# A change to a kernel

A Trainium2 kernel in raw Bass. Each change is traced through the code before it is run; then its result is given, and at the end why.

## The inputs

From the reference program:

~~~python
D_MODEL = 1024
BATCH = 1
SEQ = 256
DEPTH = 1
CHUNK = 64
CONV_DIM = D_MODEL
CONV_WIDTH = 31
GLA_HEADS = 4
GLA_DK = D_MODEL // 2
GLA_DV = D_MODEL
GLA_HK = GLA_DK // GLA_HEADS
GLA_HV = GLA_DV // GLA_HEADS
GATE_RANK = 16
GATE_TAU = 16.0
N_GROUPS = 8
EXPERTS_PER_GROUP = 8
N_EXPERTS = N_GROUPS * EXPERTS_PER_GROUP
TOP_K = 2
D_EXPERT = D_MODEL // 2
MOE_BLOCK = 128
LN_EPS = 1e-5
RMS_EPS = 1e-6
DEEPNORM_ALPHA = (2.0 * DEPTH) ** 0.25
DEEPNORM_BETA = (8.0 * DEPTH) ** -0.25
IN_SPLITS = (CONV_DIM, CONV_DIM, GLA_DK, GLA_DK, GLA_DV, GLA_DV, GATE_RANK, D_MODEL, D_MODEL)
D_IN_PROJ = sum(IN_SPLITS)
N_BRANCH = 4
BRANCH_W = D_MODEL // N_BRANCH
NEG_BIG = -1e30
LOG_FLOOR = 1e-30
HG_HEADS = 4
HG_DK = 128
HG_DV = BRANCH_W // HG_HEADS
POOL_WINDOWS = (2, 4, 8, 16)
POOL_GROUP = BRANCH_W // len(POOL_WINDOWS)
SA_HEADS = 4
SA_DH = BRANCH_W // SA_HEADS
IDX_HEADS = 8
IDX_DH = 64
TOPK_MAX = 256
Q_BLOCK = 128
N_MEM = 256
MEM_HEADS = 4
N_IN = sum(SPLIT_SIZES)
def setup_inputs(seed=0):
    out = dict(first_inputs(seed))
    for name, value in second_inputs(seed + 1).items():
        if name != "x":
            out[name + "_2"] = value
    return out
def setup_inputs(seed=0):
    import zlib
    import numpy as np
    out = dict(_drawn_inputs(seed))
    spreads = {}
    factors = {'b_in': 2.784,
     'conv_b': 3.034,
     'conv_ln_b': 4.501,
     'b_conv_out': 3.788,
     'b_gate_up': 2.757,
     'gla_norm_g': 2.8,
     'b_router_group': 5.668,
     'b_router_expert': 5.751,
     'norm_mem_2': 4.41}
    for name, (base, spread) in spreads.items():
        noise = np.random.default_rng([zlib.crc32(name.encode()), seed]).standard_normal(out[name].shape)
        drawn = base * np.exp(spread * noise) if base else spread * noise
        out[name] = __import__('jax').numpy.asarray(drawn.astype(out[name].dtype))
    for name, factor in factors.items():
        out[name] = (out[name] * factor).astype(out[name].dtype)
    return out
~~~

## The kernel

This version passes the check below. Parts that the changes do not touch are left out, as marked.

~~~python
from contextlib import ExitStack
import numpy as np
import concourse.bass as bass
from concourse import mybir
F32 = mybir.dt.float32
F32R = mybir.dt.float32r
I32 = mybir.dt.int32
ALU = mybir.AluOpType
ACT = mybir.ActivationFunctionType
AX = mybir.AxisListType.X
P = 128
T = 256
TT = T // P
D = 1024
DT = D // P
# ... lines 16 to 21 left out
NG, EPG, NE = 8, 8, 64
# ... lines 23 to 41 left out
ALPHA1 = 2.0 ** 0.25
# ... lines 43 to 47 left out
VEC_SIZES = dict(b_a=8, b_g=8, b_q=4, b_r=8, b_f=1, b_ga=8, b_gb=8, conv_w=8 * CW, conv_b=8, cln_g=8,
                 cln_b=8, b_co=8, gla_g=8, lb=4,
                 hg_g=2, pool_s=2, n_mem=8, n_mix_pre=8)
GAINS = ("b_out", "ln1_g", "ln1_b", "ln2_g", "ln2_b", "n_mix_post", "n_ffn_pre", "n_ffn_post")
STAT_SIZES = dict(bn=4 * 6, mean_var=4, sd=2, rstd=2, squares=4, part=2)
ROW_SIZES = dict(b_k=512, b_v=1024, b_rt=NG + NE)
CONST_SIZES = dict(ident=P, after=P, before=P, ones=P, j1024=P, j256=P, j64=P, chunk_of=2,
                   slot_iota=SLOTS, ln_eps=1, rms_eps=1, rounds=ROUNDS)
# ... lines 56 to 68 left out
CON2, NCON2 = columns(CONST2_SIZES)
def constants():
# ... lines 71 to 78 left out
    put("j1024", 1.0 / D)
# ... lines 80 to 85 left out
    put("rms_eps", RMS_EPS)
    d = np.zeros((P, NCON2), np.float32)
# ... lines 88 to 113 left out
    def wait_full(self, eng, group):
        b, n = self.place[group]
        eng.wait_ge(self.full[b], n)
        return b
# ... lines 118 to 122 left out
class Ring:
    def __init__(self, sem, name, slabs, slots, first=0):
# ... lines 125 to 137 left out
    def load(self, sp, banks, slab, dst, src):
        self.wait_free(sp, banks, slab)
        sp.dma_start(dst, src).then_inc(self.landed[self.slot(slab)], 16)
# ... lines 141 to 147 left out
    def done(self, ins, sem):
        ins.then_inc(sem, 1)
        self.count[sem.name] = self.count.get(sem.name, 0) + 1
        self.eng.wait_ge(sem, self.count[sem.name])
# ... lines 152 to 154 left out
SLABS1 = ["a0", "g0", "a1", "g1", "k", "v0", "v1", "q", "r0", "r1", "ga0", "ga1", "gb0", "gb1",
          "go0", "go1", "co0", "co1", "wo0", "wo1"]
SLABS2 = (["mem", "z0", "z1", "z2", "z3", "z4", "z5", "gate1_0", "gate1_1", "gate3_0", "gate3_1", "br13",
# ... lines 158 to 161 left out
class Chip:
    def __init__(self, nc, ctx, d):
# ... lines 164 to 166 left out
        with nc.sbuf_tensor("shared", [P, SHARED_COLS], F32) as self.shared:
            pass
        self.parts_of = sb("parts", SHARED_COLS, F32R)
# ... lines 170 to 179 left out
        self.banks1 = self.banks2 = Banks(self.sem, "bank")
        self.ring1 = Ring(self.sem, "ring1", SLABS1, RING2, first=RING1_FIRST)
        self.ring2 = Ring(self.sem, "ring2", SLABS2, RING2, first=RING2_FIRST)
    def sem(self, name):
        if name not in self.names:
            self.names[name] = self.ctx.enter_context(self.nc.semaphore(name))
        return self.names[name]
    def line(self, name, eng):
        return self.lines.setdefault(name, Line(eng))
    def A(self, slot, cols=2048, at=0):
        if slot >= 4:
            a = (slot - 4) * 2048 + at
            return self.shared[:, a:a + cols]
        return self.arena[:, slot * 2048 + at:slot * 2048 + at + cols]
    def parts(self, slot, cols=2048, at=0):
# ... lines 195 to 201 left out
    def tiles(self, slot, n, w=T, at=0):
        return self.A(slot, n * w, at).rearrange("p (k t) -> p k t", k=n)
    def c(self, name):
        a, n = CON[name]
        return self.con[:, a:a + n]
# ... lines 207 to 209 left out
    def v(self, name, i=0, n=1):
        a = VEC[name][0] + i
        return self.vec[:, a:a + n]
# ... lines 213 to 218 left out
    def gain(self, name):
        place = dict(b_out=(self.arena, 2 * 2048 + D), ln1_g=(self.arena, 3 * 2048), ln1_b=(self.arena, 3 * 2048 + D),
# ... lines 221 to 224 left out
    def load_gain(self, sp, name):
        sp.dma_start(self.gain(name), self.d["gains"][GAINS.index(name)]).then_inc(self.sem("gains_in"), 16)
# ... lines 227 to 238 left out
    def slab(self, slot, k=DT):
        return self.ring_cols(slot * SLOT_COLS, SLOT_COLS).rearrange("p (k n) -> p k n", k=k)
def pe_group(K, pe, banks, group, weights, acts, out=(slice(0, P), slice(0, T)), bias=None):
    b = banks.take(pe, group)
    o = K.psum[out[0], b, out[1]]
    n = len(weights)
    for k in range(n):
        m = pe.matmul(o, weights[k], acts[k], start=(k == 0), stop=(k == n - 1 and bias is None))
    if bias is not None:
        m = pe.matmul(o, K.con[32:33, CON["ones"][0]:CON["ones"][0] + P], bias, start=False, stop=True)
    m.then_inc(banks.full[b], 1)
def pe_slab_tiles(K, pe, banks, ring, slab, groups, acts, first=0, last=True):
    w = K.slab(ring.wait_landed(pe, slab))
    for m, group in enumerate(groups):
        c = (first + m) * P
        pe_group(K, pe, banks, group, [w[:, k, c:c + P] for k in range(DT)], [acts[:, k, :] for k in range(DT)])
    if last:
        ring.last_group[slab] = groups[-1]
def pe_mean_by_tile(K, pe, banks, group, x, sem):
    b = banks.take(pe, group)
    for j in range(DT):
        pe.wait_ge(K.sem(sem), j + 1)
        m = pe.matmul(K.psum[:, b, 0:T], K.c("j1024"), x[:, j, :], start=(j == 0), stop=(j == DT - 1))
# ... lines 262 to 271 left out
def act_squares(K, line, out, x, wanted, sem):
    for m in range(DT):
        line.eng.wait_ge(K.sem(wanted), m + 1)
        line.done(line.eng.activation(out[:, m, :], x[:, m, :], ACT.Square), K.sem(sem))
def act_affine(K, line, out, x, gain, shift, wanted, sem):
    for m in range(DT):
        line.eng.wait_ge(K.sem(wanted), m + 1)
        line.done(line.eng.activation(out[:, m, :], x[:, m, :], ACT.Identity, bias=K.v(shift, m), scale=K.v(gain, m)),
                  K.sem(sem))
def dve_centre(K, line, banks, group, x, sem):
    b = banks.wait_full(line.eng, group)
    for m in range(DT):
# ... lines 284 to 286 left out
        else:
            line.read(ins, banks, group)
            line.eng.sem_inc(K.sem(sem), 1)
# ... lines 290 to 293 left out
def act_std(K, line, banks, group, out, eps):
    b = banks.wait_full(line.eng, group)
    line.read(line.eng.activation(out, K.psum[:, b, 0:T], ACT.Sqrt, bias=K.c(eps)), banks, group)
def dve_rstd(K, line, banks, group, out):
    banks.wait_read(line.eng, group)
    line.done(line.eng.reciprocal(out, out), K.sem("reciprocals"))
def wide(ap, n):
    p, w = ap.shape
    return ap.unsqueeze(1).to_broadcast([p, n, w])
def upad(K):
    return K.arena[:, 2048:2048 + DT * (T + PAD)].rearrange("p (k t) -> p k t", k=DT)
class InSplit:
# ... lines 306 to 309 left out
        self.K = K
# ... lines 311 to 318 left out
        slab, i = self.SLABS[n // 4], n % 4
        w = self.K.slab(self.K.ring1.wait_landed(eng, slab))
        return w[:, 2 * i:2 * i + 2, :] if slab in self.ROWS else w[:, :, i * P:(i + 1) * P]
    def wait_read(self, eng, n):
        slab, i = self.SLABS[n // 4], n % 4
        if slab not in self.ROWS:
            name = slab[:-1] if slab[-1] in "01" else slab
            self.K.banks1.wait_full(eng, f"{name}{i + (4 if slab[-1] == '1' else 0)}")
        elif i == 3:
            self.K.banks1.wait_full(eng, f"{slab}_{TT - 1}")
        else:
            eng.wait_ge(self.K.sem("rows_read"), 3 * self.ROWS.index(slab) + i + 1)
    def high(self, L, n):
# ... lines 332 to 334 left out
        L.done(L.eng.activation(self.part(n, 0), src, ACT.Copy), self.K.sem("in_high"))
# ... lines 336 to 342 left out
def block1_pe(K, pe):
    B, R, S = K.banks1, K.ring1, K.sem
    x = K.tiles(0, DT)
    tiles = lambda name, a, n: [f"{name}{m}" for m in range(a, a + n)]
# ... lines 347 to 354 left out
    for m in range(4):
        pe.wait_ge(S(f"first_in{m}"), 16)
        pe_group(K, pe, B, f"a{m}", [w[:, j, m * P:(m + 1) * P] for j in range(DT)], [x[:, j, :] for j in range(DT)])
    R.last_group["a0"] = "a3"
    split = InSplit(K)
    def slab_tiles(slab, name, a, some=range(4)):
# ... lines 361 to 369 left out
    for slab, name, a in (("g0", "g", 0), ("a1", "a", 4), ("g1", "g", 4)):
# ... lines 371 to 373 left out
    pe_group(K, pe, B, "f", [wf[:, j, :] for j in range(DT)], [x[:, j, :] for j in range(DT)],
# ... lines 375 to 395 left out
    for t in range(TT):
        pe_group(K, pe, B, f"z_{t}", [K.f_low(RANK + 1)[:, t * P:(t + 1) * P]], [K.w_gate_up()],
# ... lines 398 to 401 left out
    for t in range(TT):
        pe_group(K, pe, B, f"later_{t}", [K.c("after")], [la[:, t, :]], out=(slice(0, P), slice(0, 512)))
# ... lines 404 to 432 left out
    pe.wait_ge(S("o_squares"), 1)
    sq = K.tiles(10, DT)
    for h in range(GH):
        pe_group(K, pe, B, f"o_ms{h}", [K.c("j256")] * 2, [sq[:, 2 * h, :], sq[:, 2 * h + 1, :]])
    slab_tiles("ga0", "ga", 0, range(3, 4))
    slab_tiles("ga1", "ga", 4)
    for i in (0, 1):
        pe.drain().then_inc(S(f"moe_read{i}"), FREED)
    for s in range(2):
        pe_slab_tiles(K, pe, B, R, f"gb{s}", tiles("gb", 4 * s, 4), x)
    pe.wait_ge(S("gla_in"), 1)
    y = K.tiles(7, DT)
    pe_slab_tiles(K, pe, B, R, "go0", tiles("go", 0, 4), y)
    pe.wait_ge(S("conv_sum"), 1)
    conv, squares = K.tiles(3, DT), K.tiles(1, DT)
    pe_group(K, pe, B, "conv_mean", [K.c("j1024")] * DT, [conv[:, j, :] for j in range(DT)])
    pe_slab_tiles(K, pe, B, R, "go1", tiles("go", 4, 2), y, last=False)
# ... lines 450 to 455 stand in the diff
        pe_slab_tiles(K, pe, B, R, f"co{s}", tiles("co", 4 * s, 4), cu)
        pe.drain().then_inc(S(f"moe_read{2 + s}"), FREED)
        if s == 0:
            pe.drain().then_inc(S("moe_read4"), FREED)
    m8 = K.tiles(8, DT)
    for s in range(2):
        w = K.slab(R.wait_landed(pe, f"wo{s}"))
        for t in range(TT):
            b = B.take(pe, f"wo{t}_{s}")
            for j in range(DT):
                if s == t == 0:
                    pe.wait_ge(S("merged1"), j + 1)
                ins = pe.matmul(K.psum[:, b, :], m8[:, j, t * P:(t + 1) * P], w[:, j, :], start=(j == 0),
                                stop=(j == DT - 1))
            ins.then_inc(B.full[b], 1)
        R.last_group[f"wo{s}"] = f"wo1_{s}"
        pe.drain().then_inc(S(f"moe_read{5 + s}"), FREED)
    pe.drain().then_inc(S("moe_read7"), FREED)
# ... lines 474 to 482 stand in the diff
    sg = K.tiles(4, DT)
    def evac(group, out, func, bias=0.0, scale=1.0, rows=slice(0, P), cols=slice(0, T)):
        b = B.wait_full(act, group)
        L.read(act.activation(out, ps[rows, b, cols], func, bias=bias, scale=scale), B, group)
    split, x = InSplit(K), K.tiles(0, DT)
    act.wait_ge(S("x_in"), 16)
    for m in range(DT):
        L.done(act.activation(split.x[0][:, m, :], x[:, m, :], ACT.Copy), S("x_high"))
    act.wait_ge(S("params_in"), 80)
    k, v, q = K.tiles(5, TT, GDK, GH * T), K.tiles(6, TT, GDV), K.tiles(5, GH)
    soft = K.tiles(10, TT, GDK)
    logit = K.tiles(10, TT, GDK, TT * GDK)
    def softplus(t):
        evac(f"z_{t}", logit[:, t, :], ACT.Copy, cols=slice(0, 512))
        L.done(act.activation(soft[:, t, :], logit[:, t, :], ACT.Abs), S("soft_steps"))
        L.done(act.activation(soft[:, t, :], soft[:, t, :], ACT.Exp, scale=-1.0), S("soft_steps"))
        L.done(act.activation(soft[:, t, :], soft[:, t, :], ACT.Ln, bias=1.0), S("soft"))
    def outputs(slab, i):
        if slab in ("g0", "g1"):
            m = i + 4 * int(slab[1])
            evac(f"g{m}", sg[:, m, :], ACT.Sigmoid, bias=K.v("b_g", m))
        elif slab == "k":
# ... lines 505 to 508 left out
            if i == 3:
                for t in range(TT):
                    evac(f"k_{t}", k[:, t, :], ACT.Copy, cols=slice(0, 512))
        elif slab == "q":
            if i == 0:
                act.wait_ge(S("q_bias"), 1)
            evac(f"q{i}", q[:, i, :], ACT.Identity, bias=K.q_bias()[:, i:i + 1], scale=float(P) ** -0.5)
        elif slab in ("v0", "v1"):
# ... lines 517 to 519 left out
            if i == 3:
                for t in range(TT):
                    evac(f"v{n}_{t}", v[:, t, 512 * n:512 * n + 512], ACT.Copy, cols=slice(0, 512))
        elif slab in ("r0", "r1"):
            m = i + 4 * int(slab[1])
            evac(f"r{m}", K.tiles(7, DT)[:, m, :], ACT.Silu, bias=K.v("b_r", m))
        elif slab in ("ga0", "ga1"):
# ... lines 527 to 529 left out
    def later():
        for t in range(TT):
            evac(f"later_{t}", kdec[:, t, :], ACT.Exp, scale=1.0 / 16.0, cols=slice(0, 512))
        evac("chunk_sum", K.chunk_decay(), ACT.Exp, scale=1.0 / 16.0, cols=slice(0, GH * NC))
    for n in range(split.units + split.BUFS):
        if n < split.units:
            split.high(L, n)
        done = n - split.BUFS
        if done < 0:
            continue
        slab, i = InSplit.SLABS[done // 4], done % 4
        outputs(slab, i)
        if slab == "v1" and i == 3:
            later()
        elif slab in ("r0", "r1") and i % 2:
            c = 2 * int(slab[1]) + i // 2
            evac(f"o{c}", o[:, :, c * CHUNK:(c + 1) * CHUNK], ACT.Copy, cols=slice(0, 512))
            if c == NC - 1:
                L.done(act.activation(K.A(10), K.A(4), ACT.Square), S("o_squares"))
        elif slab == "ga0" and i == 2:
            for h in range(GH):
# ... lines 551 to 567 stand in the diff
        L.done(act.activation(K.stat("sd", t), K.stat("mean_var", 2 * t + 1), ACT.Sqrt, bias=K.c("ln_eps")), S("row_sd"))
        for half in range(2 - t):
            g = f"turn_x{t}_{half}"
# ... lines 571 to 578 stand in the diff
    u = upad(K)
    L.done(dve.memset(K.f_low(RANK + 1), 1.0), S("ones_row"))
    L.done(dve.memset(u[:, :, 0:PAD], 0.0), S("pad"))
    sg = K.tiles(4, DT)
    split, x = InSplit(K), K.tiles(0, DT)
    dve.wait_ge(S("x_in"), 16)
    for m in range(DT):
        dve.wait_ge(S("x_high"), m + 1)
        L.done(dve.tensor_tensor(split.x[1][:, m, :], x[:, m, :], split.x[0][:, m, :].bitcast(F32), ALU.subtract),
               S("x_low"))
    dve.wait_ge(S("params_in"), 80)
    L.done(dve.tensor_scalar(K.q_bias(), K.v("b_q", 0, GH), float(P) ** -0.5, None, ALU.mult), S("q_bias"))
    conv = K.tiles(3, DT)
    cw = K.v("conv_w", 0, DT * CW).rearrange("p (k w) -> p k w", k=DT)
    taps, tap, after, turn = S("taps"), [0] * DT, [0] * DT, [0]
    def some_taps(tiles, n):
        for _ in range(n):
# ... lines 596 to 628 left out
    def next_state(c):
# ... lines 630 to 645 left out
        dve.sem_inc(S("state"), 1)
    o = K.tiles(4, DT)
    def norm_head(h):
        dve_rstd(K, L, B, f"o_ms{h}", K.rstd(h))
# ... lines 650 to 654 left out
        done = n - split.BUFS
# ... lines 656 to 674 left out
    L.done(dve.tensor_tensor(K.A(7), K.A(7), K.A(4), ALU.mult), S("gla_in"))
    some_taps(range(DT), CW * DT)
    dve.wait_ge(taps, CW * DT)
    dve.sem_inc(S("conv_sum"), 1)
# ... lines 679 to 681 left out
        B.wait_read(dve, f"gb{m}")
        L.read(dve.tensor_tensor(gb[:, m, :], ps[:, b, 0:T], gb[:, m, :], ALU.mult), B, f"go{m}")
    def gate_conv(m):
        b = B.wait_full(dve, f"co{m}")
        B.wait_read(dve, f"ga{m}")
        L.read(dve.scalar_tensor_tensor(ga[:, m, :], ps[:, b, 0:T], K.v("b_co", m), ga[:, m, :], ALU.add, ALU.mult),
               B, f"co{m}")
        L.done(dve.tensor_tensor(ga[:, m, :], ga[:, m, :], gb[:, m, :], ALU.add), S("merged1"))
    for m in range(4):
        gate_gla(m)
    b = B.wait_full(dve, "conv_mean")
    L.read(dve.tensor_tensor(conv, conv, wide(ps[:, b, 0:T], DT), ALU.subtract), B, "conv_mean")
    dve.sem_inc(S("conv_centred"), 1)
    for m in (4, 5):
        gate_gla(m)
    dve_rstd(K, L, B, "conv_var", K.rstd(0))
    L.done(dve.tensor_tensor(conv, conv, wide(K.rstd(0), DT), ALU.mult), S("conv_normed"))
# ... lines 699 to 706 stand in the diff
            for t in range(TT):
                L.done(dve.scalar_tensor_tensor(x1[:, t, :], x1[:, t, :], ALPHA1, K.gain("b_out"), ALU.mult, ALU.add),
                       S("dve_steps"))
            for a in (W.group8, W.expert8):
                L.done(dve.memset(a, NO_VALUE), S("dve_steps"))
    def add_out(t, s):
        cols = slice(512 * s, 512 * s + 512)
        g = f"wo{t}_{s}"
        b = B.wait_full(dve, g)
        L.read(dve.tensor_tensor(x1[:, t, cols], ps[:, b, :], x1[:, t, cols], ALU.add), B, g)
        L.done(dve.bn_stats(K.stat("bn", 12 * t + 6 * s, 6), x1[:, t, cols]), S("dve_steps"))
    for t in range(TT):
        add_out(t, 0)
    for t in range(TT):
        add_out(t, 1)
        L.done(dve.bn_aggr(K.stat("mean_var", 2 * t, 2), K.stat("bn", 12 * t, 12)), S("ln1_stats"))
        L.done(dve.scalar_tensor_tensor(x1[:, t, :], x1[:, t, :], K.stat("mean_var", 2 * t), K.gain("ln1_g"),
                                        ALU.subtract, ALU.mult), S("dve_steps"))
        dve.wait_ge(S("row_sd"), ROW_SD["ln1"] + t + 1)
        L.done(dve.reciprocal(K.stat("rstd", t), K.stat("sd", t)), S("dve_steps"))
        L.done(dve.scalar_tensor_tensor(x1[:, t, :], x1[:, t, :], K.stat("rstd", t), K.gain("ln1_b"),
                                        ALU.mult, ALU.add), S("x1"))
# ... lines 729 to 736 stand in the diff
    sp.dma_start(K.tiles(0, DT), by_tile(d["x"])).then_inc(S("x_in"), 16)
    w_in = by_tile(d["w_in"])
    split = InSplit(K)
    def load(slab):
        if slab in IN_COLS:
            src = w_in[:, :, IN_COLS[slab]:IN_COLS[slab] + 512]
        else:
            w = dict(co="w_conv_out", go="w_gla_out", wo="w_out")[slab[:2]]
            src = by_tile(d[w])[:, :, 512 * int(slab[2]):512 * int(slab[2]) + 512]
        i = R.index[slab] - R.slots
        before = SLABS1[i] if i >= 0 else None
        if before in InSplit.SLABS:
            split.wait_low(sp, split.unit(before) + 3)
        elif before:
            R.wait_free(sp, K.banks1, slab)
        sp.dma_start(K.slab(R.slot(slab)), src).then_inc(R.landed[R.slot(slab)], 16)
    for m in range(4):
        sp.dma_start(K.slab(R.slot("a0"))[:, :, m * P:(m + 1) * P], w_in[:, :, O_A + m * P:O_A + (m + 1) * P])\
# ... lines 755 to 766 stand in the diff
def load_params(K, eng):
    S, d = K.sem, K.d
    eng.dma_start(K.vec[:, :], d["vecs"]).then_inc(S("params_in"), 16)
    eng.dma_start(K.con[:, :], d["consts"]).then_inc(S("params_in"), 16)
    eng.dma_start(K.rowbuf[32:33, 0:NROW], d["rows"]).then_inc(S("params_in"), 16)
    eng.dma_start(K.w_gate_up(), d["w_gate_up"]).then_inc(S("params_in"), 16)
SLABS3 = [(name, e) for name in ("w1", "w3", "w2") for e in range(QUAD)]
RSLABS = 8
PAIR = 2
USES = PAIR * len(SLABS3) // RSLABS
FREED = 2
PLACES = (4, 5, 2, 3, 6, 0, 1, 7)
MOE_BANK = dict(pick=(0, 1), turn_sel=2, up=(3, 4), turn_h=5, down=(6, 7), put=(0, 1, 3, 4))
def moe_views(K):
    class V:
        x = K.tiles(0, DT)
        x_rows = K.tiles(1, TT, D)
        total = K.tiles(2, TT, D)
        picked = K.tiles(3, DT, P)
        sel = K.tiles(3, TT, P, 1024)
        wsel = K.tiles(3, TT, P, 1280)
        wsel_t = K.A(3, T, 1536)
        hidden = K.A(4, DE)
        hidden_t = K.tiles(4, ET, P, DE)
        y = K.A(4, D, 1024)
        w_router = K.tiles(5, DT, NG + NE)
        place = K.tiles(5, TT, NE, 576)
        weight = K.tiles(5, TT, NE, 704)
        chosen = K.tiles(5, TT, NE, 832)
    return V
class MoeRing:
    def __init__(self, K):
        self.K = K
# ... lines 800 to 815 left out
        eng.wait_ge(self.passed(i), n * USES + i // RSLABS + FREED + 1)
def moe_pe(K, pe):
    S, ps, B = K.sem, K.psum, K.banks1
    V = moe_views(K)
    pe.wait_ge(S("router_in"), 16)
    for t in range(TT):
        b = B.take(pe, f"logits{t}")
        o = ps[:, b, 0:NG + NE]
        for k in range(DT):
            if k % 4 == 0:
                B.wait_read(pe, f"turn_x{t}_{k // 4}")
            pe.matmul(o, V.x[:, k, t * P:(t + 1) * P], V.w_router[:, k, :], start=(k == 0), stop=False)
        pe.matmul(o, K.con[32:33, CON["ones"][0]:CON["ones"][0] + P], K.row("b_rt"), start=False, stop=True)\
          .then_inc(B.full[b], 1)
    pe.wait_ge(S("chosen"), 1)
    pe_group(K, pe, B, "before0", [K.c("before")], [V.chosen[:, 0, :]], out=(slice(0, P), slice(0, NE)))
    pe_group(K, pe, B, "before1", [K.c("ones"), K.c("before")], [V.chosen[:, 0, :], V.chosen[:, 1, :]],
# ... lines 833 to 839 stand in the diff
        n = pair * PAIR + half
        pe.wait_ge(S("sel_built"), n * 4 + 2)
        pe.wait_ge(S("total_added"), n * 4 + 1)
        for part in range(2):
            bank = MOE_BANK["pick"][part]
            for j in range(4):
                k = 4 * part + j
                for t in range(TT):
                    m = pe.matmul(ps[:, bank, j * P:(j + 1) * P], V.x_rows[:, t, k::DT],
                                  V.sel[:, t, :], start=(t == 0), stop=(t == TT - 1))
            m.then_inc(S("picked"), 1)
        if half == 0:
            pe.wait_ge(S("rounds_known"), 1)
            pe.reg_load(bound, K.rounds_int[0:1, 0:1])
        pe.wait_ge(S("picked_dve"), n + 1)
        pe.wait_ge(S("picked_act"), n + 1)
        for name, bank in zip(("w1", "w3"), MOE_BANK["up"]):
# ... lines 857 to 899 left out
        with pe.Fori(0, NQ // PAIR) as q:
            for half in range(PAIR):
                quad(r * (NQ // PAIR) + q, half)
    pe.drain().then_inc(S("moe_over"), 1)
def moe_act(K, act):
    S, ps, B, L = K.sem, K.psum, K.banks1, K.line("act", act)
    V = moe_views(K)
    W = router_views(K)
    for t in range(TT):
        b = B.wait_full(act, f"logits{t}")
        L.read(act.activation(W.logits[:, t, :], ps[:, b, 0:NG + NE], ACT.Copy), B, f"logits{t}")
    act.wait_ge(S("group_below"), 1)
    for t in range(TT):
        L.done(act.activation(W.gexp[:, t, :], W.logits[:, t, 0:NG], ACT.Exp, bias=W.group_max[:, t:t + 1],
                              accum_out=W.gsum[:, t:t + 1]), S("group_exp"))
    act.wait_ge(S("expert_below"), 1)
    for t in range(TT):
# ... lines 917 to 925 stand in the diff
        n = pair * PAIR + half
        act.wait_ge(S("picked"), n * 2 + 2)
        act.activation(K.A(3, 512, 512), ps[:, MOE_BANK["pick"][1], :], ACT.Copy).then_inc(S("picked_act"), 1)
        if half == 0:
            act.wait_ge(S("rounds_known"), 1)
            act.reg_load(bound, K.rounds_int[0:1, 0:1])
        ring.wait_passed(act, pair, last_of(half, "w1"))
        act.activation(V.hidden, ps[:, MOE_BANK["up"][0], :], ACT.Silu).then_inc(S("silu"), 1)
        act.wait_ge(S("sel_turned"), n + 1)
        act.activation(V.wsel_t, ps[:, MOE_BANK["turn_sel"], 0:T], ACT.Copy).then_inc(S("sel_saved"), 1)
        act.wait_ge(S("h_turned"), n + 1)
        act.activation(K.A(4, DE, DE), ps[:, MOE_BANK["turn_h"], :], ACT.Copy).then_inc(S("h_saved"), 1)
        ring.wait_passed(act, pair, last_of(half, "w2"))
        act.activation(K.A(4, 512, 1536), ps[:, MOE_BANK["down"][1], :], ACT.Copy).then_inc(S("y_act"), 1)
    with act.Fori(0, bound) as r:
        with act.Fori(0, NQ // PAIR) as q:
            for half in range(PAIR):
                quad(r * (NQ // PAIR) + q, half)
    x2, scratch, u_rows = K.tiles(0, TT, D), K.tiles(4, TT, D), K.tiles(3, TT, D)
    act.preload_act_table(ACT.Sqrt)
    for t in range(TT):
        act.wait_ge(S("ln2_stats"), t + 1)
        L.done(act.activation(K.stat("sd", t), K.stat("mean_var", 2 * t + 1), ACT.Sqrt, bias=K.c("ln_eps")), S("row_sd"))
    for t in range(TT):
        act.wait_ge(S("x2"), t + 1)
        L.done(act.activation(scratch[:, t, :], x2[:, t, :], ACT.Square, accum_out=K.stat("squares", t)), S("row_squares"))
        L.done(act.activation(K.stat("sd", t), K.stat("squares", t), ACT.Sqrt, bias=K.c("rms_eps"), scale=1.0 / D),
               S("row_sd"))
        act.wait_ge(S("pre_rstd"), t + 1)
        L.done(act.activation(u_rows[:, t, :], x2[:, t, :], ACT.Copy, scale=K.stat("rstd", t)), S("u_rows"))
# ... lines 956 to 979 left out
def moe_dve(K, dve):
    S, ps, B, L = K.sem, K.psum, K.banks1, K.line("dve", dve)
    V, W = moe_views(K), router_views(K)
# ... lines 983 to 992 left out
    dve.sem_inc(S("group_below"), 1)
# ... lines 994 to 1001 left out
    dve.sem_inc(S("expert_below"), 1)
# ... lines 1003 to 1006 left out
    dve.sem_inc(S("chosen"), 1)
# ... lines 1008 to 1018 left out
    b = B.wait_full(dve, "chose")
    L.read(dve.tensor_reduce(W.most, ps[:, b, 0:NE], AX, ALU.max), B, "chose")
# ... lines 1021 to 1023 left out
    def quad(pair, q, half):
        n = pair * PAIR + half
        first = q * (PAIR * QUAD) + half * QUAD
        for t in range(TT):
            dve.tensor_tensor(by_slot(V.sel[:, t, :]), wide(K.c("slot_iota"), QUAD),
# ... lines 1029 to 1043 left out
        for j, bank in enumerate(MOE_BANK["put"]):
            dve.wait_ge(S("put"), n * 4 + j + 1)
            part = K.A(2, 512, 512 * j)
            dve.tensor_tensor(part, part, ps[:, bank, :], ALU.add).then_inc(S("total_added"), 1)
        dve.wait_ge(S("total_added"), n * 4 + 5)
# ... lines 1049 to 1052 left out
        ins = dve.tensor_scalar(K.A(5, TT * NE, 576), K.A(5, TT * NE, 576), -float(SLOTS), None, ALU.add)
        ins.then_inc(S("round_moved"), 1)
        dve.wait_ge(S("round_moved"), r + 1)
    dve.sem_inc(S("puts_read"), 1)
    total, x2 = V.total, K.tiles(0, TT, D)
    for t in range(TT):
        for half in range(2):
            L.done(dve.bn_stats(K.stat("bn", 12 * t + 6 * half, 6), total[:, t, 512 * half:512 * half + 512]), step)
        L.done(dve.bn_aggr(K.stat("mean_var", 2 * t, 2), K.stat("bn", 12 * t, 12)), S("ln2_stats"))
    K.wait_gain(dve, "ln2_b")
    for t in range(TT):
        L.done(dve.scalar_tensor_tensor(x2[:, t, :], total[:, t, :], K.stat("mean_var", 2 * t), K.gain("ln2_g"),
                                        ALU.subtract, ALU.mult), step)
        dve.wait_ge(S("row_sd"), ROW_SD["ln2"] + t + 1)
        L.done(dve.reciprocal(K.stat("rstd", t), K.stat("sd", t)), step)
        L.done(dve.scalar_tensor_tensor(x2[:, t, :], x2[:, t, :], K.stat("rstd", t), K.gain("ln2_b"),
                                        ALU.mult, ALU.add), S("x2"))
# ... lines 1070 to 1086 stand in the diff
    w = {name: d[name].rearrange("e (p k) n -> p e (k n)", p=P) for name in ("w1", "w3", "w2")}
    def load(i, first, pair, use):
        i %= PAIR * len(SLABS3)
        name, e = SLABS3[i % len(SLABS3)]
        sp.wait_ge(ring.passed(i), pair * USES + use)
        sp.sem_inc(S("set_wanted"), 1)
        sp.dma_start(ring.slab(i, 1), w[name][:, bass.ds(first + (i // len(SLABS3) * QUAD + e), 1), :])\
          .then_inc(ring.landed(i), 16)
    for i in range(RSLABS):
        load(i, 0, 0, FREED)
    for t in range(TT):
        K.banks1.wait_full(sp, f"logits{t}")
    for name in ("ln2_g", "ln2_b"):
        K.load_gain(sp, name)
    sp.wait_ge(S("rounds_known"), 1)
    rounds = sp.value_load(K.rounds_int[0:1, 0:1], min_val=1, max_val=ROUNDS)
    pairs = NQ // PAIR
    whole = PAIR * len(SLABS3)
    with sp.Fori(0, rounds * pairs - 1) as n:
        for i in range(RSLABS, whole):
            load(i, (n & (pairs - 1)) * (PAIR * QUAD), n, i // RSLABS + FREED)
        for i in range(whole, whole + RSLABS):
            load(i, ((n + 1) & (pairs - 1)) * (PAIR * QUAD), n, i // RSLABS + FREED)
    for i in range(RSLABS, whole):
        load(i, (pairs - 1) * (PAIR * QUAD), rounds * pairs - 1, i // RSLABS + FREED)
    sp.wait_ge(ring.passed(3), rounds * pairs * USES + FREED)
    sp.sem_inc(S("set_wanted"), 1)
GATES = 16
LEVEL_ORDER = [6, 0, 1, 2, 3, 4, 5]
class Views2:
    def __init__(self, K):
# ... lines 1118 to 1137 left out
        self.mem = K.tiles(10, DT)
# ... lines 1139 to 1145 left out
class Split:
    def __init__(self, K):
        self.K = K
# ... lines 1149 to 1156 left out
        K, R = self.K, self.K.ring2
# ... lines 1158 to 1163 left out
        return self.part(n, low).rearrange("p (k n) -> p k n", k=DT if n < UNITS_UP else 1)
    def high(self, L, n):
        K, B, before = self.K, self.K.banks2, n - PART_BUFS
        src = self.source(L.eng, n)
        if before >= UNITS_UP:
            L.eng.wait_ge(K.sem("down_read"), before - UNITS_UP + 1)
        elif before >= 0:
            B.wait_full(L.eng, f"ff{before}")
        L.done(L.eng.activation(self.shaped(n, 0), src, ACT.Copy), K.sem("unit_high"))
    def low(self, L, n):
        K = self.K
        src = self.source(L.eng, n)
        L.eng.wait_ge(K.sem("unit_high"), n + 1)
        L.done(L.eng.tensor_tensor(self.shaped(n, 1), src, self.shaped(n, 0).bitcast(F32), ALU.subtract),
               K.sem("unit_low"))
def second_pe(K, pe):
    B, R, S, ps = K.banks2, K.ring2, K.sem, K.psum
# ... lines 1181 to 1187 stand in the diff
        pe_group(K, pe, B, f"mk{m}", [w[:, k, m * P:(m + 1) * P] for k in range(DT)], [V.mem[:, k, :] for k in range(DT)])
    def mem_values(t):
        pe_group(K, pe, B, f"mv{t}", [V.mem[:, k, t * P:(t + 1) * P] for k in range(DT)],
                 [w[:, k, 256:512] for k in range(DT)])
    mem_values(0)
    mem_values(1)
    R.last_group["mem"] = "mv1"
    for t in range(TT):
        pe.wait_ge(S("u_rows"), t + 1)
        turn_rows(K, pe, B, "turn_u", K.tiles(3, TT, D), t)
    w = K.slab(R.wait_landed(pe, "z0"))
    for m in range(4):
        b = B.take(pe, f"hq{m}")
        for k in range(DT):
            if m == 0 and k % 4 == 0:
                pe.wait_ge(S("u"), 3 + k // 4)
            ins = pe.matmul(ps[:, b, 0:T], w[:, k, m * P:(m + 1) * P], x[:, k, :], start=(k == 0), stop=(k == DT - 1))
# ... lines 1205 to 1207 left out
    def rows(w, name, c, n):
        for t in range(TT):
            pe_group(K, pe, B, f"{name}{t}", [x[:, k, t * P:(t + 1) * P] for k in range(DT)],
# ... lines 1211 to 1242 left out
    def values(name, h, v):
        r = slice(64 * (h % 2), 64 * (h % 2) + 64)
        B.wait_read(pe, f"{name}_t{h}")
        pe_group(K, pe, B, f"{name}_o{h}", [v(h, s) for s in range(TT)], [V.prob_t[h][:, s, :] for s in range(TT)],
# ... lines 1247 to 1249 left out
    def branch(i, y, slab, place):
        w = K.slab(R.wait_landed(pe, slab), 4)
        for m in range(DT):
            pe_group(K, pe, B, f"br{i}_{m}", [w[:, 2 * place + k, m * P:(m + 1) * P] for k in range(2)],
# ... lines 1254 to 1272 left out
    for m in range(2):
        pe_group(K, pe, B, f"mq{m}", [w[:, k, 200 + m * P:200 + (m + 1) * P] for k in range(DT)],
# ... lines 1275 to 1290 left out
    for g in range(4):
        r = slice(64 * (g % 2), 64 * (g % 2) + 64)
        pe_group(K, pe, B, f"pool{g}", [V.pool_w[r, g // 2, :]], [V.pz[r, g // 2, :]], out=(r, slice(0, T)))
# ... lines 1294 to 1336 left out
    for m in range(2):
        pe_group(K, pe, B, f"ho_ms{m}", [K.c("j64")], [V.relu1[:, m, :]])
# ... lines 1339 to 1372 left out
    sp = Split(K)
# ... lines 1374 to 1400 left out
def second_act(K, act):
    B, S, ps, L = K.banks2, K.sem, K.psum, K.line("act", act)
    V = Views2(K)
    def evac(group, out, func=ACT.Copy, bias=0.0, scale=1.0, rows=slice(0, P), cols=slice(0, T), sem=None):
        b = B.wait_full(act, group)
        L.read(act.activation(out, ps[rows, b, cols], func, bias=bias, scale=scale), B, group)
    def squares(out, src, sem):
        L.done(act.activation(out, src, ACT.Square), S(sem))
# ... lines 1409 to 1414 left out
    for h in range(HH):
        evac(f"hq{h}", V.qf[:, h, :], ACT.Silu)
# ... lines 1417 to 1424 left out
    for m in range(2):
        evac(f"hg{m}", V.hg[:, m, :], ACT.Silu)
# ... lines 1427 to 1431 left out
    for m in range(2):
        evac(f"sq{m}", V.sq[:, m, :], scale=ADH ** -0.5)
# ... lines 1434 to 1442 left out
    for t in range(TT):
        evac(f"iw{t}", V.iw[:, t, :], scale=IH ** -0.5, cols=slice(0, IH))
    for m in range(2):
        evac(f"mq{m}", V.mq[:, m, :], scale=ADH ** -0.5)
# ... lines 1447 to 1475 left out
    for g in range(4):
        r = slice(64 * (g % 2), 64 * (g % 2) + 64)
        evac(f"pool{g}", V.yb[r, g // 2, :], scale=K.vec[r, VEC["pool_s"][0] + g // 2:VEC["pool_s"][0] + g // 2 + 1],
             rows=r)
    for h in range(IH):
        if h >= 2:
            act.wait_ge(S("indexed"), TT * (h - 1))
        evac(f"is{h}", V.relu1 if h % 2 else V.relu2, ACT.Relu, scale=IDX_SCALE, cols=slice(0, 512))
# ... lines 1484 to 1490 left out
    for m in range(2):
        act_std(K, L, B, f"ho_ms{m}", V.relu2[:, m, :], "rms_eps")
# ... lines 1493 to 1498 left out
    sp = Split(K)
# ... lines 1500 to 1502 left out
    act.preload_act_table(ACT.Sqrt)
    scratch = K.A(10, 1024)
    for s in range(2):
        for t in range(TT):
            b = B.wait_full(act, f"oz{t}_{s}")
            L.done(act.activation(scratch[:, 0:512], ps[:, b, :], ACT.Square, accum_out=K.stat("squares", 2 * t + s)),
                   S("row_squares"))
            if s:
                act.wait_ge(S("row_part"), t + 1)
                L.done(act.activation(K.stat("sd", t), K.stat("squares", 2 * t + 1), ACT.Sqrt, bias=K.stat("part", t),
                                      scale=1.0 / D), S("row_sd"))
    for t in range(TT):
        act.wait_ge(S("h2"), t + 1)
        L.done(act.activation(scratch, V.h[:, t, :], ACT.Square, accum_out=K.stat("squares", t)), S("row_squares"))
        L.done(act.activation(K.stat("sd", t), K.stat("squares", t), ACT.Sqrt, bias=K.c("rms_eps"), scale=1.0 / D),
               S("row_sd"))
    for t in range(TT):
        for half in range(2):
            b = B.wait_full(act, f"turn_u2{t}_{half}")
            L.done(act.activation(sp.u[0][:, 4 * half:4 * half + 4, t * P:(t + 1) * P],
                                  ps[:, b, :].rearrange("p (k t) -> p k t", k=4), ACT.Copy), S("u_high"))
    for n in range(PART_BUFS, UNITS):
        sp.high(L, n)
        g, f = n - PART_BUFS, n - PART_BUFS - FT - 1
        if g < FT:
            evac(f"ff{g}", sp.gated[:, g, :], ACT.Silu)
        if 0 <= f < FT:
            act.wait_ge(S("hidden"), f + 1)
            L.done(act.activation(sp.hidden[0][:, f, :], sp.gated[:, f, :], ACT.Copy), S("hidden_high"))
    act.preload_act_table(ACT.Sqrt)
    for t in range(TT):
        for half in range(2):
            b = B.wait_full(act, f"dn{t}_{half}")
            L.done(act.activation(scratch[:, 0:512], ps[:, b, :], ACT.Square, accum_out=K.stat("squares", 2 * t + half)),
                   S("row_squares"))
        act.wait_ge(S("row_part"), TT + t + 1)
        L.done(act.activation(K.stat("sd", t), K.stat("squares", 2 * t + 1), ACT.Sqrt, bias=K.stat("part", t),
                              scale=1.0 / D), S("row_sd"))
IDX_SCALE = 64 ** -0.5
def second_dve(K, dve):
    B, S, ps, L = K.banks2, K.sem, K.psum, K.line("dve", dve)
# ... lines 1544 to 1549 left out
    dve.wait_ge(S("second_in"), 32)
# ... lines 1551 to 1553 left out
    for t in range(TT):
        for half in range(2):
# ... lines 1556 to 1560 left out
            dve.sem_inc(S("u"), 1)
# ... lines 1562 to 1565 left out
    dve.sem_inc(S("lb_below"), 1)
# ... lines 1567 to 1578 left out
    dve.sem_inc(S("forget"), 1)
    for h in range(HH):
        B.wait_read(dve, f"hq{h}")
    dve.sem_inc(S("decayed"), 2)
    def softmax(name, masked):
        mx = V.stat(8, 2 * AH)
        for h in range(AH):
# ... lines 1586 to 1595 left out
            dve.sem_inc(S(f"{name}_below"), 1)
# ... lines 1597 to 1603 left out
    def merge(i):
        for m in range(DT):
# ... lines 1606 to 1612 left out
            dve.sem_inc(S("merged"), 1)
# ... lines 1614 to 1640 left out
    def keep_largest():
# ... lines 1642 to 1651 left out
        dve.sem_inc(S("kept"), 1)
# ... lines 1653 to 1658 left out
    def decay_level(n):
# ... lines 1660 to 1664 left out
        dve.sem_inc(S("level_below"), 1)
# ... lines 1666 to 1669 left out
    def add_level(n):
        mask = K.c2("level")[:, n * P:(n + 1) * P]
        for t in range(TT):
# ... lines 1673 to 1677 left out
            L.read(dve.tensor_tensor(heads(out), heads(ps[:, b, :]), wide(mask, HH), ALU.mult), B, g)
# ... lines 1679 to 1686 left out
    dve.sem_inc(S("att_done"), 1)
# ... lines 1688 to 1690 left out
    dve.sem_inc(S("end_below"), 1)
    dve.wait_ge(S("end_exp"), 1)
    tt(K.A(5, 1024), K.A(2, 1024, 1024), d_all, ALU.mult)
    dve.sem_inc(S("keys_end"), 1)
# ... lines 1695 to 1698 left out
    for c in range(NC - 1):
# ... lines 1700 to 1712 left out
        dve.sem_inc(S("hstate"), 1)
# ... lines 1714 to 1716 left out
    for m in range(2):
        r = V.relu2[:, m, :]
        dve_rstd(K, L, B, f"ho_ms{m}", r)
# ... lines 1720 to 1726 left out
    sp = Split(K)
# ... lines 1728 to 1731 left out
    for s in range(2):
        for t in range(TT):
# ... lines 1734 to 1739 left out
            else:
                dve.wait_ge(S("row_sd"), ROW_SD["post"] + t + 1)
                L.done(dve.reciprocal(K.stat("rstd", t), K.stat("sd", t)), step)
                for half in range(2):
                    dve.sem_inc(B.free_of(f"oz{t}_{half}"), 1)
# ... lines 1745 to 1749 left out
    for t in range(TT):
        for half in range(2):
# ... lines 1752 to 1757 left out
            dve.sem_inc(S("u_low"), 1)
    for n in range(PART_BUFS, UNITS):
        sp.low(L, n)
        f = n - PART_BUFS - FT
        if 0 <= f < FT:
# ... lines 1763 to 1766 left out
            dve.sem_inc(S("hidden"), 1)
# ... lines 1768 to 1787 left out
def second_sp(K, sp):
    S, R, B, d = K.sem, K.ring2, K.banks2, K.d
    by_tile = lambda w: w.rearrange("(k p) n -> p k n", p=P)
    def load(slab, src, k=DT):
        view = K.slab(R.slot(slab), k)
        R.load(sp, B, slab, view[:, 0:src.shape[1], 0:src.shape[2]], src)
    load("mem", by_tile(d["w_mem_kv_2"]))
    for i in range(6):
        load(f"z{i}", by_tile(d["w_in_2"])[:, :, 512 * i:min(512 * i + 512, N_IN2)])
# ... lines 1797 to 1799 left out
    def gates(i, *halves):
        for s in halves or (0, 1):
            load(f"gate{i}_{s}", by_tile(d["w_gate_2"][i])[:, :, 512 * s:512 * s + 512])
    def branches(first):
        src = d["w_branch_2"].rearrange("(a b) (k p) n -> b p a k n", b=2, p=P)[first]
        slab = f"br{first}{first + 2}"
# ... lines 1806 to 1817 left out
    for name in ("n_mix_post", "n_ffn_pre"):
        K.load_gain(sp, name)
    for s in range(2):
        load(f"o{s}", by_tile(d["w_out_2"])[:, :, 512 * s:512 * s + 512])
# ... lines 1822 to 1828 left out
    for i in range(11):
        if i == 5:
            B.wait_full(sp, "oz1_1")
            K.load_gain(sp, "n_ffn_post")
# ... lines 1833 to 1835 left out
def host_arrays(inputs):
# ... lines 1837 to 1841 left out
    packed = dict(b_a=col(b[O_A:O_A + D]), b_g=col(b[O_G:O_G + D]), b_q=col(b[O_Q:O_Q + GDK]),
# ... lines 1843 to 1847 left out
                  n_mem=col(a["norm_mem_2"]), n_mix_pre=col(a["norm_mix_pre_2"]))
    gains = dict(b_out=a["b_out"], ln1_g=a["ln1_g"], ln1_b=a["ln1_b"], ln2_g=a["ln2_g"], ln2_b=a["ln2_b"], n_mix_post=a["norm_mix_post_2"], n_ffn_pre=a["norm_ffn_pre_2"],
# ... lines 1850 to 1852 left out
    out = {
        "x": np.ascontiguousarray(a["x"][0].T), "x_rows": a["x"][0], "mem": np.ascontiguousarray(a["mem_2"][0].T),
# ... lines 1855 to 1858 left out
        "w_router": np.concatenate([a["w_router_group"][0], a["w_router_expert"][0]], 1),
        "consts": con, "consts2": con2,
# ... lines 1861 to 1866 left out
INPUTS = ("x", "x_rows", "mem", "vecs", "rows", "gains", "consts", "consts2", "w_router", "w_in", "w_conv_out", "w_gate_up", "w_gla_out",
          "w_out", "w1", "w3", "w2", "w_in_2", "w_gate_2", "w_branch_2", "w_out_2", "pool_w_2", "w_mem_kv_2",
          "w_ffn_gate_up_2", "w_ffn_down_2")
def two_blocks(nc, d, out):
    with ExitStack() as ctx:
        K = Chip(nc, ctx, d)
# ... lines 1873 to 1875 left out
            block1_pe(K, pe)
            moe_pe(K, pe)
            second_pe(K, pe)
        @block.scalar
        def _(act):
            load_params(K, act)
            block1_act(K, act)
            moe_act(K, act)
            second_act(K, act)
        @block.vector
        def _(dve):
            block1_dve(K, dve)
            moe_dve(K, dve)
            second_dve(K, dve)
        @block.gpsimd
        def _(pool):
            moe_pool(K, pool)
# ... lines 1893 to 1904 stand in the diff
                for half in range(2):
                    cols = slice(512 * half, 512 * half + 512)
                    sp.wait_ge(K.sem("out"), 2 * t + half + 1)
                    sp.dma_start(out[t * P:(t + 1) * P, cols], K.tiles(1, TT, D)[:, t, cols]).then_inc(K.sem("stored"), 16)
            sp.wait_ge(K.sem("stored"), 64)
def kernel(**inputs):
    import concourse.bacc as bacc
    from concourse.bass_utils import run_bass_kernel_spmd
    arrays = host_arrays(inputs)
    arrays = {f"in_{n}": arrays[n] for n in INPUTS}
    nc = bacc.Bacc("TRN2", target_bir_lowering=False, num_devices=1)
    d = {n: nc.dram_tensor(f"in_{n}", arrays[f"in_{n}"].shape, F32, kind="ExternalInput").ap() for n in INPUTS}
    out = nc.dram_tensor("out_0", (T, D), F32, kind="ExternalOutput").ap()
    two_blocks(nc, d, out)
    r = run_bass_kernel_spmd(nc, [arrays], core_ids=[0])
    return np.ascontiguousarray(r.results[0]["out_0"])[None]
~~~

## The check

Each version is built for the chip and then run in the instruction-level simulator with its race detector on. The run must end, and the outputs must be finite and agree with the reference within bounds. A version can fail by a data race, a semaphore race, a deadlock, NaN or inf, wrong values, a read of memory that it has not written, or a refusal by the build. The simulator fills memory that was never written with NaN and refuses most reads of bytes that still belong to an earlier tile. The race detector takes semaphore waits and drains, with what follows from them, as order. Queue order serves between TensorE's matmuls and transposes, except in the row-tile case below; on another engine it does not order a compute instruction's write after an earlier compute instruction's read, whatever the distance. It also counts as data races, when nothing orders them, two engines on one PSUM bank and 32-partition quadrant, reads included; two matmuls from different row tiles of one tiling mode into one bank and quadrant; and two Pool instructions in which different Q7 cores both read or both write the same 16 partitions, the cores being counted from each operand's start partition. A wait on an engine's compute instruction covers its earlier compute instructions. Most reads of SBUF or PSUM bytes last written under another tensor's name are refused, padding included.

## Change 1, to the kernel above

~~~diff
--- before.py
+++ after.py
@@ -450,6 +450,8 @@
     pe.wait_ge(S("conv_squares"), 1)
     pe_group(K, pe, B, "conv_var", [K.c("j1024")] * DT, [squares[:, j, :] for j in range(DT)])
     pe_slab_tiles(K, pe, B, R, "go1", tiles("go", 6, 2), y, first=2)
+    pe.wait_ge(S("mem_squares"), 1)
+    pe_group(K, pe, B, "mem_ms", [K.c("j1024")] * DT, [K.tiles(6, DT)[:, j, :] for j in range(DT)])
     pe.wait_ge(S("conv_act"), DT)
     cu = K.tiles(4, DT)
     for s in range(2):
@@ -474,9 +476,6 @@
     for t in range(TT):
         pe.wait_ge(S("x1"), t + 1)
         turn_rows(K, pe, B, "turn_x", K.tiles(1, TT, D), t)
-        if t == 0:
-            pe.wait_ge(S("mem_squares"), 1)
-            pe_group(K, pe, B, "mem_ms", [K.c("j1024")] * DT, [K.tiles(4, DT)[:, j, :] for j in range(DT)])
 def block1_act(K, act):
     B, S, L = K.banks1, K.sem, K.line("act", act)
     ps = K.psum
@@ -551,17 +550,18 @@
                 act_std(K, L, B, f"o_ms{h}", K.rstd(h), "rms_eps")
     for m in range(DT):
         evac(f"gb{m}", K.tiles(9, DT)[:, m, :], ACT.Sigmoid, bias=K.v("b_gb", m))
+    act.wait_ge(S("second_in"), 32)
+    L.done(act.activation(K.A(6), K.A(10), ACT.Square), S("mem_squares"))
+    act.preload_act_table(ACT.Sqrt)
     act.wait_ge(S("conv_centred"), 1)
     L.done(act.activation(K.A(1), K.A(3), ACT.Square), S("conv_squares"))
     act_std(K, L, B, "conv_var", K.rstd(0), "ln_eps")
+    act.preload_act_table(ACT.Silu)
     act.wait_ge(S("conv_normed"), 1)
     for m in range(DT):
         L.done(act.activation(K.tiles(4, DT)[:, m, :], K.tiles(3, DT)[:, m, :], ACT.Silu,
                               bias=K.v("cln_b", m), scale=K.v("cln_g", m)), S("conv_act"))
-    act.preload_act_table(ACT.Sqrt)
-    B.wait_full(act, "co7")
-    act.wait_ge(S("second_in"), 32)
-    L.done(act.activation(K.A(4), K.A(10), ACT.Square), S("mem_squares"))
+    act_std(K, L, B, "mem_ms", K.A(5, T, 1756), "rms_eps")
     x1 = K.tiles(0, DT)
     for t in range(TT):
         act.wait_ge(S("ln1_stats"), t + 1)
@@ -571,8 +571,9 @@
             B.wait_full(act, g)
             L.read(act.activation(x1[:, 4 * half:4 * half + 4, t * P:(t + 1) * P], turned(K, B, "turn_x", t, half),
                                   ACT.Copy), B, g)
-    act_std(K, L, B, "mem_ms", K.A(5, T, 1756), "rms_eps")
     act.preload_act_table(ACT.Exp)
+    act.wait_ge(S("x1"), TT)
+    L.done(act.activation(K.A(2), K.A(1), ACT.Copy, scale=ALPHA1), S("total_added"))
 def block1_dve(K, dve):
     B, S, L = K.banks1, K.sem, K.line("dve", dve)
     ps = K.psum
@@ -699,8 +700,15 @@
     for m in (6, 7):
         gate_gla(m)
     x1, W = K.tiles(1, TT, D), router_views(K)
+    mem, mem_rstd = K.tiles(10, DT), K.A(5, T, 1756)
     for m in range(DT):
         gate_conv(m)
+        if m == 0:
+            dve_rstd(K, L, B, "mem_ms", mem_rstd)
+        else:
+            for j in (m - 1,) if m < DT - 1 else (m - 1, m):
+                L.done(dve.scalar_tensor_tensor(mem[:, j, :], mem[:, j, :], K.v("n_mem", j), mem_rstd, ALU.mult,
+                                                ALU.mult), S("mem_normed"))
         if m == 3:
             dve.wait_ge(S("x_rows_in"), 16)
             K.wait_gain(dve, "ln1_b")
@@ -729,8 +737,6 @@
     g = f"turn_x{TT - 1}_1"
     B.wait_full(dve, g)
     L.read(dve.tensor_copy(K.tiles(0, DT)[:, 4:8, (TT - 1) * P:], turned(K, B, "turn_x", TT - 1, 1)), B, g)
-    dve_rstd(K, L, B, "mem_ms", K.A(5, T, 1756))
-    dve.sem_inc(S("mem_rstd"), 1)
 def block1_sp(K, sp):
     S, R, d = K.sem, K.ring1, K.d
     by_tile = lambda w: w.rearrange("(k p) n -> p k n", p=P)
@@ -755,12 +761,19 @@
           .then_inc(S(f"first_in{m}"), 16)
     load("g0")
     sp.dma_start(K.wf[:, :].rearrange("p (k r) -> p k r", k=DT), w_in[:, :, O_F:O_F + RANK]).then_inc(S("params_in"), 16)
-    for slab in SLABS1[2:]:
+    for slab in SLABS1[2:-4]:
+        load(slab)
+    sp.wait_ge(S("o_squares"), 1)
+    sp.dma_start(moe_views(K).w_router, d["w_router"].rearrange("(k p) n -> p k n", p=P)).then_inc(S("router_in"), 16)
+    sp.wait_ge(S("gla_in"), 1)
+    K.banks1.wait_full(sp, "ga7")
+    sp.dma_start(K.A(11, NCON2), d["consts2"]).then_inc(S("second_in"), 16)
+    sp.dma_start(K.tiles(10, DT), d["mem"].rearrange("(k p) t -> p k t", p=P)).then_inc(S("second_in"), 16)
+    K.load_gain(sp, "b_out")
+    for slab in SLABS1[-4:]:
         load(slab)
     K.banks1.wait_full(sp, "conv_var")
     sp.dma_start(K.tiles(1, TT, D), d["x_rows"].rearrange("(t p) n -> p t n", p=P)).then_inc(S("x_rows_in"), 16)
-    sp.wait_ge(S("gla_in"), 1)
-    K.load_gain(sp, "b_out")
     sp.wait_ge(S("conv_act"), DT)
     for name in ("ln1_g", "ln1_b"):
         K.load_gain(sp, name)
@@ -833,7 +846,7 @@
              out=(slice(0, P), slice(0, NE)))
     pe_group(K, pe, B, "chose", [K.c("ones"), K.c("ones")], [V.chosen[:, 0, :], V.chosen[:, 1, :]],
              out=(slice(0, P), slice(0, NE)))
-    for g in ("mem_ms", "before0", "before1", "chose"):
+    for g in ("before0", "before1", "chose"):
         B.wait_read(pe, g)
     ring, bound = MoeRing(K), pe.alloc_register("pe_rounds")
     def quad(pair, half):
@@ -917,9 +930,6 @@
         L.done(act.activation(W.eexp[:, t, :], W.masked[:, t, :], ACT.Exp, bias=W.expert_max[:, t:t + 1]), S("expert_exp"))
     act.wait_ge(S("over"), 1)
     L.done(act.activation(W.over, W.over, ACT.Copy, accum_out=W.count), S("rounds_counted"))
-    for m in range(DT):
-        mem = K.tiles(10, DT)[:, m, :]
-        L.done(act.activation(mem, mem, ACT.Copy, scale=K.v("n_mem", m)), S("mem_scaled"))
     ring, bound = MoeRing(K), act.alloc_register("act_rounds")
     last_of = lambda half, name: ring.index(half, name, QUAD - 1)
     def quad(pair, half):
@@ -1070,17 +1080,11 @@
 def moe_pool(K, pool):
     S, B, W, L = K.sem, K.banks1, router_views(K), K.line("pool", pool)
     step = S("pool_steps")
-    pool.wait_ge(S("x1"), TT)
-    pool.tensor_scalar(K.A(2), K.A(1), ALPHA1, None, ALU.mult).then_inc(S("total_added"), 1)
     B.wait_read(pool, "chose")
     L.done(pool.tensor_scalar(W.over, K.c("rounds"), W.most, None, ALU.is_lt), S("over"))
     pool.wait_ge(S("rounds_counted"), 1)
     L.done(pool.tensor_copy(K.rounds_int[:, :], W.count), step)
     pool.sem_inc(S("rounds_known"), 1)
-    pool.wait_ge(S("mem_scaled"), DT)
-    pool.wait_ge(S("mem_rstd"), 1)
-    mem = K.tiles(10, DT)
-    pool.tensor_tensor(mem, mem, wide(K.A(5, T, 1756), DT), ALU.mult).then_inc(S("mem_normed"), 1)
 def moe_sp(K, sp):
     S, d = K.sem, K.d
     ring = MoeRing(K)
@@ -1181,7 +1185,7 @@
     V = Views2(K)
     names = lambda n, a, c: [f"{n}{m}" for m in range(a, a + c)]
     x = V.u
-    pe.wait_ge(S("mem_normed"), 1)
+    pe.wait_ge(S("mem_normed"), DT)
     pe.wait_ge(S("puts_read"), 1)
     w = K.slab(R.wait_landed(pe, "mem"))
     for m in range(2):
@@ -1893,12 +1897,6 @@
         @block.sync
         def _(sp):
             block1_sp(K, sp)
-            sp.wait_ge(K.sem("o_squares"), 1)
-            sp.dma_start(moe_views(K).w_router, d["w_router"].rearrange("(k p) n -> p k n", p=P))\
-              .then_inc(K.sem("router_in"), 16)
-            sp.wait_ge(K.sem("gla_in"), 1)
-            sp.dma_start(K.A(11, NCON2), d["consts2"]).then_inc(K.sem("second_in"), 16)
-            sp.dma_start(K.tiles(10, DT), d["mem"].rearrange("(k p) t -> p k t", p=P)).then_inc(K.sem("second_in"), 16)
             moe_sp(K, sp)
             second_sp(K, sp)
             for t in range(TT):
~~~

### Trace

Step 1. The hunks, in order.
- PE: `mem_ms` moves from between the two `turn_x` turns to after `go7`; its operand moves from slot 4 to slot 6.
- ACT: the square of A(10) goes to A(6), before `conv_centred`; `act_std` for `mem_ms` into A(5, T, 1756) moves to after the SiLUs. The product ALPHA1 * A(1) into A(2) moves from Pool to ACT.
- DVE: the reciprocal of `mem_ms` and eight `scalar_tensor_tensor` on slot 10 go into the `gate_conv` loop; `mem_normed` now counts 8; `mem_rstd` goes.
- SP: `w_router` (slot 5), `consts2` (slot 11), `mem` (slot 10) and `b_out` are loaded before co0..wo1.
- MoE: the `mem_ms` wait, the `mem_scaled` copies and the Pool steps go. Second block: PE waits `mem_normed` for DT.

Step 2. Can the new waits form a cycle? SP first loads `SLABS1[2:-4]`, a1 to go1, then waits `o_squares`, `gla_in` and `ga7`. PE reaches these needing only slabs up to ga1 and ACT and DVE work printed before them, none of which needs co0. ACT finishes its gb evacuations, then waits `second_in` 32: two DMAs of 16 each, so 32 means both landed. PE stops at `mem_squares` only after issuing `conv_var` and go6, go7. Before that, PE waits `conv_squares`, which ACT issues after `mem_squares`; that needs only SP, gla_in, ga7 and gb. Nothing there waits for co0. SP's go1 load may wait for an older slab to be consumed; ACT and DVE consume it without the new DMAs. No cycle.

Step 3. ACT after that: `conv_centred` from DVE, square, `conv_var`, `conv_normed`, eight SiLUs, then `mem_ms`. DVE reaches `conv_normed` with go0..go5, conv_mean and conv_var. PE issues `mem_ms` before its wait on `conv_act`, so ACT's wait for the full bank is met. DVE waits for `mem_ms` to be read only after `gate_conv(0)`, whose co0 needs the SiLUs; ACT goes straight on to `mem_ms`. Closed.

Step 4. Banks. With eight banks taken in turn (the rule of `take` is left out), the order is go3, conv_mean, go4, go5, conv_var, go6, go7, mem_ms, co0. `mem_ms` reuses go2's bank, read by `gate_gla(2)` before `conv_mean`. co0 reuses go3's, and co7 reuses `mem_ms`'s, read by ACT without co7. wo0_0 reuses co0's. At the MoE entry the last eight groups are turn_x0_1, turn_x1_0, turn_x1_1, logits0, logits1, before0, before1, chose. PE waits on the turns itself, `chosen` follows the logits reads, and the last three are waited in the edited loop. Dropping `mem_ms` from that loop loses nothing. The number of groups before the second block is unchanged.

Step 5. Is slot 6 free when ACT writes the squares? It held `v`, `K.tiles(6, TT, GDV)`, read by PE for the GLA. `second_in` follows `gla_in`, which follows the o groups and `o_ms`, so those matmuls have completed. Operands of the split input are covered by `ga7`, the last unit PE multiplies in split form, since gb uses plain `x`. ACT writes all 2048 columns, and PE reads the same bytes through `tiles(6, DT)` under the name `shared`. The MoE views stop at slot 5; `MoeRing` loads slot 6 only behind `moe_read4`.

Step 6. Slot 5. q fills columns 0..1024 and k 1024..2048. `w_router` takes 8 * 72 = 576 columns, after `o_squares`, which follows the evacuation of the last o chunk and thereby PE's reads of q. `act_std` writes 1756..2012, inside k; ACT has then passed `conv_normed`, a DVE increment after `gla_in`, so reads of k by DVE are over. The router fields printed end at 960; the views in `router_views` shared the slot with this area before too.

Step 7. Does the earlier `consts2`, or `w_router`, land on something still in use? Before, SP had also passed `conv_act`; now only `gla_in` and `ga7` stand. `K.rstd(h)` is written after `o_squares`, and `K.rstd(0)` is reused for `conv_var` after `gla_in`. Its address is in left-out lines, as are la, kdec and the state. No printed line puts it in slot 5 or 11, so this stays an open risk, not a finding.

Step 8. `mem` in slot 10. The o squares there were read by `o_ms`, and `gla_in` depends on the rstds of all heads. softplus's use is far earlier. DVE never waits `second_in` in block 1, but ACT waited it, PE waited `mem_squares`, ACT read the bank and DVE waits that read. That chain orders the load, and ACT's read of `mem`, before the in-place update.

Step 9. The DVE loop: m = 0 does the reciprocal. m = 1 gives j = 0, m = 4 gives j = 3, m = 7 gives j = 6 and 7. Eight `mem_normed`, each j once, matching `pe.wait_ge(S("mem_normed"), DT)`. Operands: SBUF column tiles, a [P, 1] scalar `n_mem` from `vec`, covered by `params_in` 80, and `mem_rstd`, all from partition 0. That is legal, and the product equals the former two-step one. `dve_rstd` ends in `line.done`, which waits before the first reading.

Step 10. `b_out` goes to arena columns 5120..6144. `upad` ends at 2048 + 8 * (256 + PAD); with CW 31, PAD is about 30, so near 4336. No overlap with the taps still running. The gains keep their order b_out, ln1_g, ln1_b, and DVE waits through ln1_b before reading b_out. An earlier tenant of those columns would be in unseen lines.

Step 11. `total_added` on ACT: it waits `x1` 2, so DVE's reads of b_out and its writes of A(1) are over. Copy with an immediate scale is legal, SBUF to SBUF. ACT's own wait wants 1; DVE's increments come only after `put`, which needs PE past `total_added` 1 and ACT's later MoE work. Only ACT can meet it. DVE's first read of total follows PE's `put`, so it sees the write. Pool now starts at the wait on `chose`, after `W.most` was written; its reading of `K.c("rounds")` is ordered through DVE's `params_in`. The removed `mem_rstd` and `mem_scaled` have no printed waiter left.

Step 12. Weighing. Counts, banks and chains agree, and no printed line shows a fault. The riskiest new access is the early DMA of `consts2` and `mem` into slots 11 and 10, closed as far as printed by `sp.wait_ge(S("gla_in"), 1)` and `K.banks1.wait_full(sp, "ga7")`; the unseen place of `K.rstd` leaves a remaining chance of a data race. A pass is forecast.

Verdict before the run: it passes the check (chance of passing: 77 in 100).

### Result

The version passed the check. It also gave the right result on a Trainium2 chip.

## Why change 1 passed

A near version failed with a data race:

~~~text
RaceCondition: Single-core race (core 0)
WRITE(shared) without proper synchronization with prior op READ(parts) which is PE instruction #1005, but this WRITE is only synchronized with PE instructions through #954. The current op is SDMA packets on HWDGE queue of SP (qSPDynamicHW) engines 0,1,2,3,4,5,6,7,8,9,10,11,12,13,14,15 (#22 on engine 0).
Prior Instruction I-1175 :  PE Matmult out=[dt.float32@psum_set+3584:[[4096, 128], [1, 256]]] in=[dt.float32r@parts_set+14336:[[24576, 128], [1, 256]], dt.float32r@parts_set+19456:[[24576, 128], [1, 128]]] start_tensor_calc=False stop_tensor_calc=False tile_size=(128, 128) tile_position=(0, 0) 
[cut]
~~~

From that version to this one:

~~~diff
--- before.py
+++ after.py
@@ -767,4 +767,5 @@
     sp.dma_start(moe_views(K).w_router, d["w_router"].rearrange("(k p) n -> p k n", p=P)).then_inc(S("router_in"), 16)
     sp.wait_ge(S("gla_in"), 1)
+    K.banks1.wait_full(sp, "ga7")
     sp.dma_start(K.A(11, NCON2), d["consts2"]).then_inc(S("second_in"), 16)
     sp.dma_start(K.tiles(10, DT), d["mem"].rearrange("(k p) t -> p k t", p=P)).then_inc(S("second_in"), 16)
~~~

The riskiest move is the DMA of `consts2`, `K.A(11, NCON2)`, ahead of co0. Slot 11 starts at column (11 - 4) * 2048 = 14336 of `shared`. The message's prior read is a PE Matmult on `parts_set+14336`, 256 wide: a part of the split input, seen through the alias `parts` of the same memory.

`sp.wait_ge(S("gla_in"), 1)` does not cover that read. `gla_in` depends on PE through the `o_ms` groups and, by way of the split buffers, through `ga4`, but the rest of `slab_tiles("ga1", "ga", 4)` comes after that on PE and still uses the split input. The near version's write was ordered only through PE #954, while the read is #1005, likely one of these ga matmuls; the cut message does not name the DMA, likely `consts2`.

`K.banks1.wait_full(sp, "ga7")` waits for the last ga group; by the check's rule a wait on an engine's compute instruction covers its earlier compute instructions, so every split read is done. gb uses plain `x`. In the earlier kernel these loads followed `block1_sp`, whose `conv_var` and `conv_act` waits lie behind ga7 on PE. The deciding rule is the check's, confirmed by the message.

The trace in hindsight. The forecast was right. Step 5 decided it: "Operands of the split input are covered by `ga7`", repeated in step 12, is the protection the near run shows; it did not give the address, column 14336, where `consts2` lands. Step 7 says "now only `gla_in` and `ga7` stand", but SP also waits `o_squares` before them; for `consts2` the omission is harmless. For `w_router`, which step 7 also names, the sentence is false: that DMA is issued before both waits, behind `o_squares`, the wait step 6 rightly relies on. Its open doubt about `K.rstd`, on left-out lines, is settled for the checker by the pass. Bank turns in step 4, PAD in step 10, the router views in step 6 and the unseen DVE lines in step 8 rest on left-out code. The recounted numbers hold: eight `mem_normed`, `second_in` 32, router fields to 960, `b_out` at 5120 to 6144.

To carry over. When a DMA into a reused buffer is moved earlier, list every reader of those columns under any alias and find, per engine, the last reading instruction; a wait on a result that depends only on earlier instructions of that engine does not cover it.
